# A change to a kernel

A Trainium2 kernel in raw Bass. Each change is traced through the code before it is run; then its result is given, and at the end why.

## The inputs

From the reference program:

~~~python
D_MODEL = 1024
BATCH = 1
SEQ = 256
DEPTH = 1
DEC_BATCH = 8
DEC_SEQ = 8
PAST_LEN = 2048
PAGE_SIZE = 128
S5_WIDTH = D_MODEL // 2
S5_GROUP = 16
S5_NGROUPS = S5_WIDTH // S5_GROUP
S5_STATE = 64
RWKV_WIDTH = D_MODEL - S5_WIDTH
RWKV_HEAD = 64
RWKV_HEADS = RWKV_WIDTH // RWKV_HEAD
RWKV_IN = 4 * RWKV_WIDTH
IN_WIDTH = S5_WIDTH + RWKV_IN
MIX_WIDTH = S5_WIDTH + RWKV_WIDTH
LORA_DECAY = 64
LORA_AAA = 64
LORA_GATE = 128
DECAY_SCALE = 0.6065306597
N_MEM = 256
MEM_HEADS = 4
MEM_HEAD_DIM = D_MODEL // MEM_HEADS
MEM_SCALE = MEM_HEAD_DIM ** -0.5
N_EXPERTS = 32
TOP_K = 4
D_FF = D_MODEL
SWIGLU_LIMIT = 7.0
SWIGLU_ALPHA = 1.702
MOE_BLOCK = 128
RMS_EPS = 1e-5
GN_EPS = 64e-5
kernel_name = "hymba_s5_rwkv7_memxattn_moe_step"
~~~

The reference program's inputs, by name, type and shape:

~~~text
x_prompt: float32 [1, 256, 1024]
x_sample: float32 [8, 8, 1024]
mem_prompt: float32 [1, 256, 1024]
state_s5_re: float32 [1, 8, 32, 64]
state_s5_im: float32 [1, 8, 32, 64]
state_rwkv_shift: float32 [1, 8, 2048]
state_rwkv_wkv: float32 [1, 8, 8, 64, 64]
cache_mem_k: float32 [1, 8, 256, 4, 256]
cache_mem_v: float32 [1, 8, 256, 4, 256]
norm_mix_g: float32 [1, 1024]
w_in: float32 [1, 1024, 2560]
s5_lambda_re: float32 [1, 32, 64]
s5_lambda_im: float32 [1, 32, 64]
s5_log_dt: float32 [1, 32]
s5_b_re: float32 [1, 32, 64, 16]
s5_b_im: float32 [1, 32, 64, 16]
s5_c_re: float32 [1, 32, 16, 64]
s5_c_im: float32 [1, 32, 16, 64]
s5_d: float32 [1, 512]
s5_glu_w: float32 [1, 512, 512]
s5_glu_b: float32 [1, 512]
rwkv_mu: float32 [1, 6, 512]
rwkv_w0: float32 [1, 512]
rwkv_w1: float32 [1, 512, 64]
rwkv_w2: float32 [1, 64, 512]
rwkv_a0: float32 [1, 512]
rwkv_a1: float32 [1, 512, 64]
rwkv_a2: float32 [1, 64, 512]
rwkv_g1: float32 [1, 512, 128]
rwkv_g2: float32 [1, 128, 512]
rwkv_k_k: float32 [1, 512]
rwkv_k_a: float32 [1, 512]
rwkv_r_k: float32 [1, 8, 64]
rwkv_ln_w: float32 [1, 512]
rwkv_ln_b: float32 [1, 512]
w_out: float32 [1, 1024, 1024]
norm_ca_g: float32 [1, 1024]
norm_mem_g: float32 [1, 1024]
w_cq: float32 [1, 1024, 1024]
w_mem_kv: float32 [1, 1024, 2048]
w_co: float32 [1, 1024, 1024]
norm_ffn_g: float32 [1, 1024]
router_w: float32 [1, 1024, 32]
router_b: float32 [1, 32]
ex_w_gu: float32 [1, 32, 1024, 2048]
ex_b_gu: float32 [1, 32, 2048]
ex_w_down: float32 [1, 32, 1024, 1024]
ex_b_down: float32 [1, 32, 1024]
norm_final_g: float32 [1024]
~~~

## The kernel

This version passes the check below. Parts that the changes do not touch are left out, as marked.

~~~python
from contextlib import ExitStack
import numpy as np
import concourse.bass as bass
from concourse import mybir
F32 = mybir.dt.float32
U32 = mybir.dt.uint32
I32 = mybir.dt.int32
ALU = mybir.AluOpType
ACT = mybir.ActivationFunctionType
AX = mybir.AxisListType
P = 128
D = 1024
KT = D // P
TP, NB, TS = 256, 8, 8
T = TP + NB * TS
NM = 256
W5 = 512
CT = W5 // P
GC, NS = 16, 64
BL = 8
NBL = T // BL
PBL = TP // BL
PAIRS = 4
HN = 64
# ... lines 25 to 45 left out
for _name, _n in (("ident", 128), ("ones", 128), ("iota", 128), ("earlier", 128), ("sign", 1), ("ident64", 64), ("onerow", 64),
                  ("headones", 128), ("level", 6 * 64), ("strict", 128), ("incl", 128), ("seqmask", 8), ("carry", T), ("window", T)):
# ... lines 48 to 59 left out
EARLY = 3
PRE = (["in"] * 10 + ["memk"] * 4 + ["glu"] + ["memv"] * 4 + ["out"] * 4 + ["cq"] * 4
# ... lines 62 to 65 left out
def _slots():
    order = [c % EARLY for c in range(MIXER_CHUNKS)]
    free = [s for s in range(EARLY + 1, SLOTS)] + [EARLY] + [order[-EARLY + i] for i in range(EARLY)]
# ... lines 69 to 88 left out
M0 = EARLY * CHUNK
LATE = M0 + CHUNK
ROW = CT * T
RW = [LATE + ROW * i for i in range(12)]
# ... lines 93 to 95 left out
MK, MV, MEMT = (_keep.take(2048) for _ in range(3))
WORK = _keep.at
_w = Regions(WORK)
N1, UWIN, FO, EO, S5O, PWO, UT = (_w.take(n) for n in (KT * T, 8 * T, 1024, 1024, NS5P, 448, CT * (T + 7)))
X0T, YL, KKO, MIX, PEND, SHIFT = (_w.take(n) for n in (T, T, 256, KT * T, 48, 144))
RW += [N1 + ROW * i for i in range(8)]
CAO = RW[10]
# ... lines 103 to 119 left out
YB, HOME_LOAD, GFIN = HOME, 8, HG
assert _w.at <= RX and HTOK >= SMWO + SMW["router_w"][1] and BIAS >= MEMT
LOAD_AT = [EXTRA_AT[EXTRA.index(n)] if c is None else CHUNK * min(EXPERT_SLOT[c:c + 2]) for n, c in enumerate(LOAD_CHUNKS)]
assert all(c is None or abs(EXPERT_SLOT[c] - EXPERT_SLOT[c + 1]) == 1 for c in LOAD_CHUNKS)
assert SCAN + 1024 <= SLOTS * CHUNK and RW[19] + ROW <= X0T and _w.at <= TOTAL
# ... lines 125 to 132 stand in the diff
             ("shares", 1), ("shares", 2), ("gelu", 2), ("c", 3), ("gated", 2), ("blk", 3), ("scan", 3), ("y", 3), ("in", "r3"), ("in", "v0"),
             ("out", 3), ("mix", "r"), ("lora_up", 0), ("in", "v1"), ("memnorm", 0), ("in", "v2"), ("in", "v3"), ("kk", 0), ("gelu", 3),
             ("mix", "v"), ("gated", 3), ("lora_down", 0), ("knorm", 0), ("decays", 0), ("memk", 0), ("decay_exp", 0), ("memk", 1),
             ("memk", 2), ("memk", 3), ("memk", 4), ("memk", 5), ("glu", 0)]
TILES4 = range(4)
GRAM_ORDER = (4, 0, 1, 2, 3)
def rwkv_names():
    yield from [f"t{a}{i}" for i in TILES4 for a in "bvka"]
    yield from [f"g{a}{i}" for i in GRAM_ORDER for a in "bk"]
    yield from [f"y0_{i}" for i in TILES4]
    for lv in range(1, 6):
        for i in TILES4:
# ... lines 145 to 161 left out
def job_names():
    yield from ["pa_x", "u0", "ss_x", "u1", "u2", "u3"]
    for kind, n in MIX_ORDER:
        if kind == "par":
            yield from [f"er{n}", f"ei{n}", f"kk{n}"]
        elif kind == "in":
            yield n
        elif kind == "memsum":
            yield "pa_m"
        elif kind == "memtotal":
            yield "ss_m"
        elif kind == "blk":
# ... lines 174 to 176 left out
        elif kind == "lora_up":
            yield from ["lw", "la", "lg"]
        elif kind == "lora_down":
            yield from [f"{a}{i}" for a in ("dw", "da", "dg") for i in TILES4]
        elif kind == "memk":
            yield f"mk{n}"
        elif kind == "knorm":
            yield from [f"kn{i}" for i in TILES4]
        elif kind == "glu":
# ... lines 186 to 225 left out
        elif name in ROUTER_BANKS:
            bank = ROUTER_BANKS[name]
        elif name in RWKV_JOBS:
# ... lines 229 to 241 left out
def build(nc, a, o):
    with ExitStack() as ctx:
        BIG = ctx.enter_context(nc.sbuf_tensor("big", [P, TOTAL], F32))
        ps = [ctx.enter_context(nc.psum_tensor(f"bank{i}", [P, 512], F32)) for i in range(8)]
        u_dram = nc.dram_tensor("u_windows", [W5 + 1, T], F32)
        sems = {}
        def S(name):
            if name not in sems:
                sems[name] = ctx.enter_context(nc.semaphore(name))
            return sems[name]
# ... lines 252 to 256 left out
        def view(at, *shape, lo=0, hi=P):
            n = int(np.prod(shape))
            v = BIG[lo:hi, at:at + n]
            names = "abcd"[:len(shape)]
            if len(shape) == 1:
                return v
            return v.rearrange(f"p ({' '.join(names)}) -> p {' '.join(names)}", **dict(zip(names, shape)))
        def con(name, lo=0, hi=P):
            at, n = CON[name]
            return BIG[lo:hi, CONO + at:CONO + at + n]
# ... lines 267 to 273 left out
        def over(ap, axis, n):
            v = ap.unsqueeze(axis)
            shape = list(v.shape)
            shape[axis] = n
            return v.to_broadcast(shape)
# ... lines 279 to 299 left out
        memT = view(MEMT, KT, NM)
        m0 = view(M0, CT, NB, HN)
        mkT, mv = view(MK, KT, NM), view(MV, 2, D)
        mix = view(MIX, KT, T)
        uT = view(UT, CT, T + 7)
        uwins = [view(at, 8, T) for at in (UWIN, RW[8])]
        F_r, F_i = (view(FO + 512 * i, PAIRS, P) for i in range(2))
        E_r, E_i = (view(EO + 512 * i, PAIRS, P) for i in range(2))
        ca_r, ca_i = (view(CAO + 1024 * i, PAIRS, BL, 32) for i in range(2))
        pw_r, pw_i = (view(PWO + 144 * i, BL + 1, 16) for i in range(2))
        x0 = view(X0T, 2, PAIRS, NBL)
        kkz = view(KKO, 8, 32)
        R = [view(at, CT, T) for at in RW]
        Rc = [view(at, CT, NC, CH) for at in RW]
        xsq, memsq, rm = view(UWIN, KT, T), view(RW[8], KT, NM), view(MK, NM)
        xg, first_ones = view(RW[4], KT, T), view(MIX, P)
        prj = {"r": R[0], "k": R[1], "v": R[2], "z": R[3]}
        dlt = {"r": R[4], "k": R[5], "v": R[6], "z": R[7]}
        PRJ_ORDER = ("r", "k", "v", "z")
        hidden = {nm: view(RW[8] + i * T, T) for i, nm in enumerate(("dw", "da", "dg"))}
        cbd_r, cbd_i = s5p("cr", 16, 32), s5p("ci", 16, 32)
        xes = [view(SCAN + 320 * i, 2, PAIRS, NBL) for i in range(2)]
        w1, w2 = (view(SCAN + 768 + 64 * i, 2, PAIRS, NB) for i in range(2))
        turn_r, turn_i, rho = view(MV + 1024, PBL, 16), view(MV + 1536, PBL, 16), view(SCAN + 240, 16)
        fade = view(MK + 1536, 16, PBL)
        turned, sums = (view(CAO + 2048 + 256 * i, 2, PAIRS, PBL) for i in range(2))
        cc_r, cc_i = view(RX, 16, GC), view(YL, 16, GC)
        yl = [mix[:, CT + 1 + ct % 3, :] for ct in range(CT)]
# ... lines 328 to 330 left out
        ar = view(RW[10], CT, NC, 2, CH)
# ... lines 332 to 335 left out
        M = view(RW[16], PC, CT, HN)
        um, vm = (view(at, 2, NB // 2 * HN) for at in (RW[0], RW[17]))
        own, seq4 = view(RW[8] + 512, CT, 2, HN), view(RW[8] + 1024, NB // 2)
# ... lines 339 to 365 left out
        prob, sprob = view(PROB, MH, 2, NM), view(SPROB, 2, NM)
# ... lines 367 to 409 left out
        def _(sp):
# ... lines 411 to 413 left out
            sp.dma_start(view(VECO, NVEC), a["vecs"]).then_inc(S("vecs_in"), 16)
            for c in range(NPRE):
                if c == 1:
                    sp.dma_start(view(S5O, NS5P), a["s5p"]).then_inc(S("s5p_in"), 16)
                if c == EARLY:
# ... lines 419 to 425 stand in the diff
                    if SLOT[c] == EARLY:
                        sp.wait_ge(S("wkv_stored"), 16)
                if PREV[c] is not None:
                    computed(sp, LAST_JOB[PREV[c]])
                sp.dma_start(view(SLOT[c] * CHUNK, CHUNK), a["dense"][c]).then_inc(ring_full[SLOT[c]], 16)
# ... lines 431 to 436 left out
            def load(n, e, odd, first=False):
                j, one = n // 2, e * 2 + n % 2
                src = a["w_gu"][one, j * 2 * P:(j + 1) * 2 * P, :].rearrange("(p i) n -> p (i n)", i=2) if j < 4 else \
# ... lines 440 to 445 left out
                sp.dma_start(view(to, 2 * CHUNK), src).then_inc(full, 16)
            def last_loads(it, e, odd, last=False):
                for n in range(8, 12):
# ... lines 449 to 453 left out
                    load(n, e, odd)
            def first_last_loads():
                for n in range(HOME_LOAD + 1, 12):
                    if n % 2:
                        sp.wait_ge(S("load_used"), (n - HOME_LOAD - 1) // 2 + 1)
                    load(n, 0, 0, first=True)
            for n, c in enumerate(LOAD_CHUNKS):
                if n == EXTRA[0]:
# ... lines 462 to 464 left out
                    sp.dma_start(rbias, bass.AP(a["router_b"].tensor, 0, [[0, P], [1, NE]])).then_inc(S("rbias_in"), 16)
# ... lines 466 to 470 left out
                load(n, 0, 0, first=True)
# ... lines 472 to 474 left out
            load(HOME_LOAD, 0, 0, first=True)
# ... lines 476 to 478 left out
            def second_pair():
                for n in range(8):
# ... lines 481 to 488 left out
                    load(n, 1, 1)
                last_loads(1, 1, 1)
            def load_pair(it, e, odd, last=False):
                for n in range(8):
# ... lines 493 to 500 left out
                    load(n, e, odd)
# ... lines 502 to 519 left out
            sp.dma_start(gfin, bass.AP(g, 0, [[0, P], [1, D]])).then_inc(S("gfin_in"), 16)
            for n, h in enumerate((slice(0, CAP), slice(CAP, P))):
                sp.dma_start(gfin2[h, :], bass.AP(g, n * 512, [[0, CAP], [1, 512]])).then_inc(S("gfin_in"), 16)
# ... lines 523 to 534 left out
        def _(pe):
# ... lines 536 to 548 left out
            def partial_sums(job, src, n, ones, ready):
                b = start_job(job)
                for k in range(KT):
                    pe.wait_ge(S(ready), k + 1)
                    last = mm(b[32 * (k % 4):32 * (k % 4) + 32, 0:n], ones[:, 0:32], src[:, k, :], start=(k < 4), stop=(k >= 4))
# ... lines 554 to 558 left out
            def dense(job, w, src, n, kt=KT):
                b = start_job(job)
                for k in range(kt):
                    last = mm(b[:, 0:n], w[:, k, :], src[:, k, :], start=(k == 0), stop=(k == kt - 1))
                end_job(last, job)
            def dense_stream(first, i, job, src, n):
                dense(job, chunk(first + i // 2, 2, KT, P)[:, i % 2], src, n)
            ones, ident, headones = con("ones"), con("ident"), con("headones")
            pe.wait_ge(S("first_ones"), 1)
            partial_sums("pa_x", xsq, T, first_ones, "xsq")
# ... lines 569 to 577 left out
            def s5_params(ct):
                pe.wait_ge(S("s5_f"), ct + 1)
                for nm, src in (("er", F_r), ("ei", F_i)):
                    b = start_job(f"{nm}{ct}")
                    for q in range(PAIRS):
                        last = nc.tensor.transpose(b[:, q * P:(q + 1) * P], src[:, q, :], ident)
                    end_job(last, f"{nm}{ct}")
                b = start_job(f"kk{ct}")
                for q in range(PAIRS):
                    mm(b[:, 32 * q:32 * q + 32], F_r[:, q, :], cbd_r[:, PAIRS * ct + q, :], start=True, stop=False)
                    last = mm(b[:, 32 * q:32 * q + 32], F_i[:, q, :], cbd_i[:, PAIRS * ct + q, :], start=False, stop=True)
                end_job(last, f"kk{ct}")
            def s5_block(ct):
                pe.wait_ge(S("uwin"), (BL - 1) * (ct + 1))
                uwin = uwins[ct % 2]
                stored(pe, f"ei{ct}")
                b = start_job(f"ve{ct}")
                for q in range(PAIRS):
                    for g in range(2):
                        for ri, e in ((0, E_r), (1, E_i)):
                            at = (ri * PAIRS + q) * NBL
                            last = mm(b[64 * g:64 * g + 64, at:at + NBL], e[:, q, 64 * g:64 * g + 64],
                                      uwin[:, 2 * q + g, BL - 1::BL], start=True, stop=True)
                end_job(last, f"ve{ct}")
                stored(pe, f"kk{ct}")
                b = start_job(f"loc{ct}")
                for g in range(2):
                    for q in range(PAIRS):
                        last = mm(b[32 * q:32 * q + 32, 0:T], kkz[:, 2 * q + g, :], uwin[:, 2 * q + g, :],
                                  start=(g == 0), stop=(g == 1))
                end_job(last, f"loc{ct}")
            def s5_out(ct):
# ... lines 610 to 612 left out
                for j in range(BL):
                    for ri, c in ((0, ca_r), (1, ca_i)):
                        for q in range(PAIRS):
                            last = mm(b[32 * q:32 * q + 32, j * NBL:(j + 1) * NBL], c[:, q, BL - 1 - j, :], x0[:, ri, q, :],
                                      start=(ri == 0), stop=(ri == 1))
                end_job(last, f"st{ct}")
            def mem_k(i):
                pe.wait_ge(S("nmem"), KT)
                dense_stream(FIRST["memk"], i, f"mk{i}", memT, NM)
            def fill(job, k):
                b = start_job(job) if k == 0 else ps[JOB[job][0]]
                if job.startswith("mk"):
                    n = int(job[2])
                    ins = mm(b[:, 0:NM], chunk(FIRST["memk"] + n // 2, 2, KT, P)[:, n % 2, k, :], memT[:, k, :],
# ... lines 627 to 633 left out
            def lora_up():
                pe.wait_ge(S("smw_in"), 16)
                pe.wait_ge(S("z_mixed"), 12)
                for job, w, n, src in (("lw", smw("w1", CT, 64), 64, R[4]), ("la", smw("a1", CT, 64), 64, R[5]),
                                       ("lg", smw("g1", CT, P), P, R[6])):
                    b = start_job(job)
                    for k in range(CT):
                        last = mm(b[0:n, 0:T], w[:, k, :], src[:, k, :], start=(k == 0), stop=(k == CT - 1))
                    end_job(last, job)
            def lora_down():
# ... lines 644 to 648 left out
            def head_sums(nm, src, ready=None, each=0):
                for i in TILES4:
# ... lines 651 to 653 left out
                    end_job(mm(b[:, 0:T], headones, src[:, i, :], start=True, stop=True), f"{nm}{i}")
            for kind, n in MIX_ORDER:
                if kind == "in":
                    dense_stream(FIRST["in"] + 2 + 2 * IN_ORDER.index(n[0]), int(n[1]), n, n1, T)
                elif kind == "memsum":
                    pe.wait_ge(S("consts_in"), 16)
                    partial_sums("pa_m", memsq, NM, ones, "memsq")
                elif kind == "memtotal":
                    total_sums("ss_m", "pa_m", rm, ones)
                elif kind == "par":
                    s5_params(n)
                elif kind == "blk":
# ... lines 666 to 668 left out
                elif kind == "lora_up":
                    lora_up()
                elif kind == "lora_down":
                    lora_down()
                elif kind == "memk":
                    mem_k(n)
                elif kind == "knorm":
                    head_sums("kn", R[6], "kk_squares")
                elif kind == "glu":
                    pe.wait_ge(S("s5_gelu"), CT)
                    w = chunk(FIRST["glu"], CT, CT, P)
                    for i in TILES4:
                        dense(f"gl{i}", w[:, i], mix, T, kt=CT)
# ... lines 682 to 684 left out
            for i in TILES4:
                for nm, src in (("b", Rc[6]), ("v", Rc[2]), ("k", Rc[7]), ("a", ar[:, :, :, 0, :])):
                    b = start_job(f"t{nm}{i}")
                    for c in range(NC):
                        for _, h in halves:
                            last = mm(b[h, c * CH:(c + 1) * CH], src[h, i, c, :], con("ident64")[h, :], start=True, stop=True)
                    end_job(last, f"t{nm}{i}")
            for i in GRAM_ORDER:
                for nm, src in (("b", Rc[6]), ("k", Rc[7])):
                    b = start_job(f"g{nm}{i}")
                    for n in range(4):
                        t, c = (i, n) if i < 4 else (n, PC)
                        for _, h in halves:
                            last = mm(b[h, n * P:(n + 1) * P], src[h, t, c, :],
                                      ar[h, t, c, :, :].rearrange("p a b -> p (a b)"), start=True, stop=True)
                    end_job(last, f"g{nm}{i}")
            for i in TILES4:
                pe.wait_ge(S("a_level"), i + 1)
                b = start_job(f"y0_{i}")
                for c in range(NC):
                    for _, h in halves:
                        last = mm(b[h, c * CH:(c + 1) * CH], al[h, i, c, :], con("ident64")[h, :], start=True, stop=True)
# ... lines 707 to 776 left out
            for i in TILES4:
                pe.wait_ge(S("u_sample"), 1)
                b = start_job(f"ys{i}")
                for _, h in halves:
                    mm(b[h, 0:CH], vT[h, i, PC, :], C2[h, i, PC, :], start=True, stop=False)
                    mm(b[h, 0:CH], U[h, i, PC, :], C1[h, i, PC, :], start=False, stop=False)
                    last = mm(b[h, 0:CH], own[h, i, 1, :], con("ident64")[h, :], start=False, stop=True)
# ... lines 784 to 1061 left out
            def last_pair(it, e, r, odd):
# ... lines 1063 to 1128 left out
                for _, part in sides:
                    last = mm(ps[2][part, 0:1], con("ident64"), row_sq[:, 3:4], start=True, stop=True)
# ... lines 1131 to 1133 left out
        def _(act):
            step = Steps(act, "act_steps")
            af = nc.scalar.activation
            def copy(dst, job, src=None):
                b = computed(act, job)
                step.read_out(af(dst, b[:, 0:T] if src is None else src(b), ACT.Identity), job)
            eps_rms, eps_gn = view(EPS, 1), view(EPS + 1, 1)
            def inverse_root(dst, src, scale, eps, signal, job=None):
                ins = af(dst, src, ACT.Ln, scale=scale, **({} if eps is None else {"bias": eps}))
                step.read_out(ins, job) if job else step(ins)
                step(af(dst, dst, ACT.Exp, scale=-0.5), signal)
# ... lines 1145 to 1151 left out
            for k in range(KT):
                act.wait_ge(S(f"x_in{2 * k // KT}"), 16)
                step(af(xsq[:, k, :], xT[:, k, :], ACT.Square), "xsq")
# ... lines 1155 to 1157 left out
            step(af(rho, view(SCAN, 16), ACT.Exp, scale=float(BL)), "s5_rho")
# ... lines 1159 to 1163 left out
            def store_rows(ct):
                stored(act, f"u{ct}")
                to = bass.AP(u_dram, T + ct * P * T, [[T, 8], [8 * T, GC], [1, T]])
                act.dma_start(to, uT[:, ct, 7:]).then_inc(S(f"u_stored{ct}"), 16)
            def load_windows(ct):
                if ct >= 2:
# ... lines 1170 to 1177 stand in the diff
            store_rows(1)
            act.wait_ge(S("mem_in"), 16)
# ... lines 1180 to 1185 stand in the diff
                copy(E_r, f"er{ct}", lambda b: b[:, :].rearrange("p (q n) -> p q n", q=PAIRS))
                copy(E_i, f"ei{ct}", lambda b: b[:, :].rearrange("p (q n) -> p q n", q=PAIRS))
                if ct == 0:
                    act.wait_ge(S("kk_zero"), 1)
                b = computed(act, f"kk{ct}")[:, 0:128].rearrange("p (q n) -> p q n", q=PAIRS)
                dst = view(KKO, PAIRS, 2, 32)
# ... lines 1192 to 1198 stand in the diff
            act.wait_ge(S("consts_in"), 16)
            for kind, n in MIX_ORDER:
                if kind == "in":
                    copy(prj[n[0]][:, int(n[1]), :], n)
                elif kind == "par":
                    s5_params(n)
                elif kind == "load":
                    load_windows(n)
                elif kind == "win":
# ... lines 1208 to 1214 stand in the diff
                    if n >= 2:
                        act.wait_ge(S("s5_x0"), n - 1)
                    else:
                        act.wait_ge(S("s5_tables"), 1)
                    copy(xes[n % 2], f"ve{n}", lambda b: b[:, 0:2 * PAIRS * NBL].rearrange("p (r q n) -> p r q n", r=2, q=PAIRS))
                elif kind == "gelu":
                    act.wait_ge(S("gelu_arg"), n + 1)
                    step(af(mix[:, n, :], mix[:, n, :], ACT.Tanh, scale=float(np.sqrt(2 / np.pi))), "gelu_tanh")
                elif kind == "lora_up":
                    for job, dst, rows, fn in (("lw", hidden["dw"], 64, ACT.Tanh), ("la", hidden["da"], 64, ACT.Identity),
# ... lines 1225 to 1227 left out
                elif kind == "lora_down":
# ... lines 1229 to 1237 left out
                elif kind == "decay_exp":
                    act.wait_ge(S("decay_sums"), 1)
                    step(af(R[12], R[13], ACT.Exp, scale=-DECAY), "decay_exps")
                    step(af(R[9], R[13], ACT.Exp, scale=DECAY), "decay_exps")
                elif kind == "memk":
                    copy(mkT[:, n, :], f"mk{n}", lambda b: b[:, 0:NM])
                elif kind == "knorm":
                    stored(act, "kn3")
                    inverse_root(R[15], R[15], 1.0, None, "kk_norm")
                elif kind == "glu":
                    for i in TILES4:
                        b = computed(act, f"gl{i}")
                        step.read_out(af(view(UWIN, CT, T)[:, i, :], b[:, 0:T], ACT.Sigmoid, scale=0.5, bias=vec("s5_glu_b", i)), f"gl{i}")
# ... lines 1251 to 1291 left out
            for i in TILES4:
                b = computed(act, f"va{i}")
                step.read_out(af(gn[:, i, :], b[:, 0:T], ACT.Ln, scale=1.0 / HN, bias=eps_gn), f"va{i}")
            for i in TILES4:
                step(af(gn[:, i, :], gn[:, i, :], ACT.Exp, scale=-0.5), "gn")
            for n in range(KT):
                stored(act, f"o{n}")
                step(af(nT[:, n, :], xT[:, n, :], ACT.Identity, scale=vec("norm_ca_g", n)), "x1g")
# ... lines 1300 to 1303 left out
            for h in range(MH):
                act.wait_ge(S("neg_max"), h + 1)
                b = computed(act, f"sp{h}")
                for t in range(2):
                    i = 2 * h + t
                    ins = af(prob[:, h, t, :], b[:, t * NM:(t + 1) * NM], ACT.Exp, bias=mx[:, i:i + 1], scale=SCALE, accum_out=sm[:, i:i + 1])
                    step.read_out(ins, f"sp{h}") if t else step(ins)
            for g in range(2):
                act.wait_ge(S("neg_max"), MH + g + 1)
                b, i = computed(act, f"sb{g}"), 8 + g
                step.read_out(af(sprob[:, g, :], b[:, 0:NM], ACT.Exp, bias=mx[:, i:i + 1], scale=SCALE, accum_out=sm[:, i:i + 1]), f"sb{g}")
# ... lines 1315 to 1322 left out
            for g in range(2):
                for half in range(2):
                    b = computed(act, f"ox{g}{half}")[:, :].rearrange("p (n i r) -> p n i r", n=4, i=4)
                    for n in (0, 2):
                        h = (4 * half + n) // 2
                        dst = oT[:, 4 * half + n:4 * half + n + 2, TP + 32 * g:TP + 32 * g + 32].rearrange("p n (i t) -> p n i t", i=4)
                        ins = af(dst, b[:, n:n + 2, :, h * TS:(h + 1) * TS], ACT.Identity)
# ... lines 1330 to 1339 left out
            for h in range(2):
                for t in range(TT):
                    b, rows = computed(act, f"th{t}{h}"), slice(0, tile_rows[t])
                    step.read_out(af(htok[rows, t, h * 512:h * 512 + 512], b[rows, :], ACT.Identity, scale=rxt[rows, t:t + 1]), f"th{t}{h}")
            act.wait_ge(S("top_shifted"), 1)
            step(af(g4, g4, ACT.Exp), "top_exp")
            def copy_row(h, at):
                act.wait_ge(psum_full[5 + h], at)
                af(hrow[:, h * 512:h * 512 + 512], ps[5 + h][:, :], ACT.Identity).then_inc(psum_free[5 + h], 1)
            def copy_xte(h, at):
                bank = (4, 6)[h]
                act.wait_ge(psum_full[bank], at)
                af(xte[:, 4 * h:4 * h + 4, :], ps[bank][:, :].rearrange("p (k c) -> p k c", k=4), ACT.Identity).then_inc(psum_free[bank], 1)
# ... lines 1353 to 1356 left out
            def expert(it, e, r, odd):
                def sigmoid(h):
                    act.wait_ge(psum_free[h], nth(h, "up", it))
                    af(sig, hg, ACT.Sigmoid, scale=ALPHA).then_inc(S("sigmoid"), 1)
                def copy_act(h, bank):
                    act.wait_ge(psum_full[bank], nth(bank, "act", it))
                    af(actT[:, 4 * h:4 * h + 4, :], ps[bank][:, :].rearrange("p (k c) -> p k c", k=4), ACT.Identity).then_inc(psum_free[bank], 1)
                sigmoid(0)
                act.wait_ge(psum_full[4], nth(4, "gates", it))
                af(gtt, ps[4][:, 0:T], ACT.Identity).then_inc(psum_free[4], 1)
# ... lines 1367 to 1373 left out
                for h, bank in enumerate((7, 4)):
                    act.wait_ge(psum_full[bank], nth(bank, "down", it))
                    af(yb[:, h * 512:h * 512 + 512], ps[bank][:, :], ACT.Identity).then_inc(psum_free[bank], 1)
            def last_pair(it, e, r, odd):
# ... lines 1378 to 1381 left out
                af(gtt, ps[4][:, 0:T], ACT.Identity).then_inc(psum_free[4], 1)
                for h in range(2):
                    act.wait_ge(psum_free[h], nth(h, "up", it))
                    af(sig, hg, ACT.Sigmoid, scale=ALPHA).then_inc(S("sigmoid"), 1)
                for h in range(2):
                    act.wait_ge(S("last_act"), h + 1)
                    af(actT[:, 4 * h:4 * h + 4, :], ps[LAST_ACT[h]][:, :].rearrange("p (k c) -> p k c", k=4), ACT.Identity).then_inc(S("last_act_copied"), 1)
                step(af(view(EPS + 2, 1), view(EPS, 1), ACT.Sqrt))
                for h in range(2):
                    act.wait_ge(S("last_down"), h + 1)
                    af(yb[:, h * 512:h * 512 + 512], ps[LAST_DOWN[h]][:, :], ACT.Identity).then_inc(S("last_rows"), 1)
# ... lines 1393 to 1395 left out
                step(af(rxt[:, 0:1], row_sq[:, 2:3], ACT.Sqrt, scale=1.0 / D, bias=first_half[:, 0:1]), "y_sqrt")
                square(3)
                square(4)
                step(af(rxt[:, 1:2], row_sq[:, 4:5], ACT.Sqrt, scale=1.0 / D, bias=first_half[:, 1:2]), "y_sqrt")
                act.wait_ge(S("y_both"), 1)
                step(af(rxt[:, 2:3], ps[2][:, 0:1], ACT.Sqrt, scale=1.0 / D, bias=eps_rms), "y_sqrt")
            all_passes(act, expert, last_pair)
        @block.gpsimd
        def _(pool):
# ... lines 1405 to 1415 left out
            def power(lo, n, src, by):
                (sr, si), (qr, qi) = src, (over(x, 1, n) for x in by)
# ... lines 1418 to 1436 left out
            step(nc.gpsimd.tensor_copy(fade[:, :, 1:], over(rho, 2, PBL - 1)), "s5_tables")
            def advance(dst, src, lr, li):
                a_r = over(lr, 2, NB)
                a_i = over(li, 2, NB)
                step(tt(w1, src, over(a_r, 1, 2), ALU.mult))
                step(tt(w2[:, 0], src[:, 1], a_i, ALU.mult))
                step(tt(w2[:, 1], src[:, 0], a_i, ALU.mult))
# ... lines 1444 to 1446 left out
            def f_matrices(ct):
                computed(pool, f"kk{ct - 1}")
                qs = slice(PAIRS * ct, PAIRS * ct + PAIRS)
                fr, fi = (x.rearrange("p q (j c) -> p q j c", j=BL) for x in (F_r, F_i))
                tmp = view(MK + 1024, PAIRS, BL, GC)
                pr, pi = (over(p[:, 1:BL + 1, qs].rearrange("p j q -> p q j"), 3, GC) for p in (pw_r, pw_i))
                br, bi = (over(s5p(nm, 16, GC)[:, qs, :], 2, BL) for nm in ("br", "bi"))
# ... lines 1454 to 1459 left out
            def scan(ct):
# ... lines 1461 to 1476 left out
            for ct in range(CT):
                scan(ct)
# ... lines 1479 to 1482 left out
        def _(dve):
# ... lines 1484 to 1516 left out
            one_r, one_i = pw_r[:, BL - 1, :], pw_i[:, BL - 1, :]
            step(tt(one_r, t[0], t[3], mul))
            step(tt(one_i, t[0], t[2], mul))
            step(v.memset(pw_r[:, BL, :], 1.0))
            step(v.memset(pw_i[:, BL, :], 0.0))
# ... lines 1522 to 1536 left out
            br, bi = s5p("br", 16, GC), s5p("bi", 16, GC)
            cr, ci = over(t[8], 2, GC), over(t[9], 2, GC)
            m = [view(SCAN + 256 + 256 * i, 16, GC) for i in range(3)]
# ... lines 1540 to 1547 left out
            def cmul(dst, src, by, n, signal=None):
                (dr, di), (sr, si), (qr, qi) = dst, src, by
                qr, qi = over(qr, 1, n), over(qi, 1, n)
# ... lines 1551 to 1561 left out
            step(tt(cc_r, cbd_r[:, :, 0:GC], cbd_r[:, :, GC:], add))
            step(tt(cc_i, cbd_i[:, :, 0:GC], cbd_i[:, :, GC:], add))
            prev = view(VECO + VEC["prev"][0], 4, CT, NB)
            DELTA = R[7]
            def delta(c):
# ... lines 1567 to 1578 left out
            def mixes(c):
                delta(c)
                share(c, prj[c], "rkv".index(c))
            def f_matrices(ct):
                if ct:
                    computed(dve, f"kk{ct - 1}")
                qs = slice(PAIRS * ct, PAIRS * ct + PAIRS)
                shape = "p q (j c) -> p q j c"
                fr, fi = F_r.rearrange(shape, j=BL), F_i.rearrange(shape, j=BL)
                tmp = view(RW[7], PAIRS, BL, GC)
                pr, pi = (over(p[:, 1:BL + 1, qs].rearrange("p j q -> p q j"), 3, GC) for p in (pw_r, pw_i))
                br, bi = (over(s5p(nm, 16, GC)[:, qs, :], 2, BL) for nm in ("br", "bi"))
# ... lines 1591 to 1596 left out
            def c_matrices(ct):
# ... lines 1598 to 1600 left out
                pr, pi = (over(p[:, 0:BL, qs].rearrange("p j q -> p q j"), 3, GC) for p in (pw_r, pw_i))
                cr, ci = (over(c[:, qs, :], 2, BL) for c in (cc_r, cc_i))
                first, other = (view(MV + 512 * i, PAIRS, BL, GC) for i in range(2))
                if ct == 0:
                    dve.wait_ge(S("ca_zero"), 1)
                for dst, x, y, op in ((ca_r, cr, ci, add), (ca_i, ci, cr, sub)):
                    step(tt(first, pr, x, mul))
                    step(tt(other, pi, y, mul))
                    for g in range(2):
                        h = slice(64 * g, 64 * g + 64)
                        step(tt(dst[h, :, :, GC * g:GC * g + GC], first[h], other[h], op), "s5_ca")
            def scan_blocks(ct):
# ... lines 1613 to 1619 left out
                step(tt(turned, xp, over(c, 1, 2), mul))
# ... lines 1621 to 1623 left out
                step(tt(turned[:, 1], turned[:, 1], sums[:, 1], sub))
                for i in range(2):
                    step(v.tensor_tensor_scan(sums[:, i].rearrange(flat), fade[:, qs].rearrange(flat), turned[:, i].rearrange(flat), 0.0, mul, add))
                step(tt(xp, sums, over(c, 1, 2), mul))
                step(tt(turned[:, 0], sums[:, 1], s, mul))
                step(tt(turned[:, 1], sums[:, 0], s, mul))
                step(tt(xp[:, 0], xp[:, 0], turned[:, 0], sub))
                step(tt(xp[:, 1], xp[:, 1], turned[:, 1], add), "s5_scanned")
            def s5_local(ct):
                b = computed(dve, f"loc{ct}")
                step.read_out(stt(yl[ct], uT[:, ct, 7:], vec("s5_d", ct), b[:, 0:T], mul, add), f"loc{ct}")
            def s5_gelu(ct):
                b = computed(dve, f"st{ct}")
                y = yl[ct].rearrange("p (c j) -> p j c", j=BL)
                step.read_out(tt(y, y, b[:, 0:T].rearrange("p (j c) -> p j c", j=BL), add), f"st{ct}")
                z = mix[:, ct, :]
                step(stt(z, yl[ct], 0.044715, yl[ct], mul, mul))
                step(stt(z, z, 1.0, yl[ct], add, mul), "gelu_arg")
            def s5_gated(ct):
                dve.wait_ge(S("gelu_tanh"), ct + 1)
                step(stt(mix[:, ct, :], mix[:, ct, :], 1.0, yl[ct], add, mul), "s5_gelu")
            kk, w, a_, k, r, prod = R[4], R[3], R[7], R[1], R[0], Rc[12]
            def kk_squares():
                computed(dve, "lg")
                for i in TILES4:
                    step(ts(kk[:, i, :], R[1][:, i, :], vec("rwkv_k_k", i), None, mul))
                step(tt(R[6], kk, kk, mul), "kk_squares")
            def decays():
                stored(dve, "dw3")
                for i in TILES4:
                    step(v.tensor_tensor_scan(R[13][:, i, :], con("carry"), R[3][:, i, :], 0.0, mul, add), "decay_sums" if i == 3 else None)
# ... lines 1655 to 1664 left out
                step(tt(kk, kk, R[15], mul))
                step(tt(R[6], kk, a_, mul))
# ... lines 1667 to 1684 left out
            def glu():
                for i in TILES4:
                    stored(dve, f"gl{i}")
                for i in TILES4:
                    step(stt(mix[:, i, :], mix[:, i, :], 0.5, view(UWIN, CT, T)[:, i, :], mul, mul), "s5_gated")
            def mem_norm():
                dve.wait_ge(S("rm"), 1)
                dve.wait_ge(S("mem_in"), 16)
                dve.wait_ge(S("memsq"), KT)
                for k in range(KT):
                    step(stt(memT[:, k, :], memT[:, k, :], vec("norm_mem_g", k), rm, mul, mul), "nmem")
            dve.wait_ge(S("consts_in"), 16)
            for kind, n in MIX_ORDER:
                if kind == "mix":
                    mixes(n)
                elif kind == "delta":
                    delta(n)
                elif kind == "shares":
                    share("z", R[4 + n], 3 + n)
                elif kind == "memnorm":
                    mem_norm()
                elif kind == "f":
                    f_matrices(n)
                elif kind == "c":
                    c_matrices(n)
                elif kind == "y":
                    s5_local(n)
                elif kind == "scan":
                    scan_blocks(n)
                elif kind == "gelu":
                    s5_gelu(n)
                elif kind == "gated":
                    s5_gated(n)
                elif kind == "kk":
                    kk_squares()
                elif kind == "decays":
                    decays()
            keys()
            glu()
            strict, incl = (con(nm).rearrange("p (a n) -> p a n", a=2) for nm in ("strict", "incl"))
            level = con("level").rearrange("p (l n) -> p l n", l=6)
            def a_level(lv, i):
                n = NC if lv < 3 else PC
                step(tt(al[:, i, 0:n], AT[:, i, 0:n], over(level[:, lv], 1, n), mul), "a_level")
            for i in GRAM_ORDER:
                kind, blocks = (0, lambda x: x[:, i, 0:PC]) if i < 4 else (1, lambda x: x[:, :, PC])
                for nm, first, second in (("b", AT, C1), ("k", BT, C2)):
# ... lines 1732 to 1736 left out
                    else:
                        step(tt(blocks(first), b[:, :, 0, :], over(strict[:, kind], 1, 4), mul))
                    step.read_out(tt(blocks(second), b[:, :, 1, :], over(incl[:, kind], 1, 4), mul), f"g{nm}{i}")
            for i in TILES4:
                b = computed(dve, f"y0_{i}")[:, 0:T].rearrange("p (c n) -> p c n", c=NC)
                step.read_out(tt(X[:, i], b, over(con("ident64"), 1, NC), add), f"y0_{i}")
                step(tt(XI[:, i], al[:, i], over(con("ident64"), 1, NC), add))
# ... lines 1744 to 1754 left out
            seq = con("seqmask")
            step(tt(seq4, seq[:, 0:4], seq[:, 4:8], add))
            for i in TILES4:
                tmp = view(RW[8], 2, NB // 2, HN)
                b = computed(dve, f"us{i}")[:, :].rearrange("p (a s n) -> p a s n", a=2, s=NB // 2)
                step.read_out(tt(tmp, b, over(over(seq4, 2, HN), 1, 2), mul), f"us{i}")
# ... lines 1761 to 1765 left out
            for c in range(PC):
# ... lines 1767 to 1770 left out
                scale = over(pend[:, :, c], 2, HN)
                if c:
                    step.read_out(tt(M[:, c], b, M[:, c - 1], add), f"m_{c}")
                    step(tt(M[:, c], M[:, c], scale, mul), "m_ready")
                else:
                    step.read_out(tt(M[:, 0], b, scale, mul), "m_0")
            step(tt(U[:, :, PC], own[:, :, 0], H[:, :, PC], add), "u_sample")
            for i in TILES4:
                if i >= 2:
                    computed(dve, f"sf{i - 2}1")
                for src, dst, signal in ((U, um, None), (vT, vm, "uv_masked")):
                    step(tt(dst[:, i % 2].rearrange("p (s n) -> p s n", s=NB // 2), over(src[:, i, PC], 1, NB // 2), over(seq4, 2, HN), mul), signal)
            for i in TILES4:
# ... lines 1784 to 1786 left out
                step(tt(m0[:, i], m0[:, i], over(pend[:, i, PC:], 2, HN), mul), "m0_done")
# ... lines 1788 to 1791 left out
            for i in TILES4:
# ... lines 1793 to 1796 left out
                step(tt(mix[:, CT + i, :], y, R[5][:, i, :], mul), "mix_ready")
# ... lines 1798 to 1815 left out
            for g in range(2):
                b = computed(dve, f"sb{g}")
                step(v.reduce_max(mx[:, 8 + g:9 + g], b[:, 0:NM], AX.X))
                step(ts(mx[:, 8 + g:9 + g], mx[:, 8 + g:9 + g], -SCALE, None, mul), "neg_max")
            for h in range(MH):
                stored(dve, f"sp{h}")
                step(v.reciprocal(sm[:, 2 * h:2 * h + 2], sm[:, 2 * h:2 * h + 2]))
                step(tt(prob[:, h], prob[:, h], over(sm[:, 2 * h:2 * h + 2], 2, NM), mul), "prob")
# ... lines 1824 to 1827 left out
            ident4 = con("ident").rearrange("p (r e) -> p e r", r=4)
            for n in range(KT):
# ... lines 1830 to 1832 left out
                if n == 2:
# ... lines 1834 to 1838 left out
                    step(cp(biasrow.rearrange("p (s c) -> p s c", s=2), over(pick[:, 0:2], 2, CAP)), "bias_picked")
# ... lines 1840 to 1863 left out
            step(tt(eq4, over(over(con("iota")[:, 0:NE], 1, TOPK), 1, TT), over(idxf[:, :, 0:TOPK], 3, NE), ALU.is_equal))
# ... lines 1865 to 1867 left out
            step(tt(g4, top[:, :, 0:TOPK], over(top[:, :, 0], 2, TOPK), sub), "top_shifted")
            tabt = tab4.rearrange("p n a t s -> p a t n s")
            iota = over(con("iota")[:, 0:CAP], 1, 2 * TT)
# ... lines 1871 to 1873 left out
            step(stt(sel6, iota, 1.0, over(ranks, 2, CAP), add, ALU.is_equal), "selected")
# ... lines 1875 to 1880 left out
            step(tt(g4, g4, over(gsum, 2, TOPK), mul))
            step(tt(eqg, eq4, over(g4, 3, NE), mul))
# ... lines 1883 to 1886 left out
            step(cp(gate4.rearrange("p t (r e) -> p t r e", r=4), over(gate, 2, 4)), "gates")
# ... lines 1888 to 1901 left out
            def expert(it, e, r, odd, last=False):
# ... lines 1903 to 1908 left out
                tt(selg6, sel6, over(weights, 2, CAP), mul).then_inc(S("weighted"), 1)
                dve.wait_ge(S("weighted"), it + 1)
                if last:
                    step(v.memset(wide[:, P:], 0.0))
                    step(cp(wide[:, 0:P], con("ident")), "wide")
                else:
                    chain(cp(cur[:, 0:12], tab.rearrange("p e s -> p (e s)")[:, bass.ds(e * 12 + 12, 12)]))
                    dve.wait_ge(psum_full[6], nth(6, "sum5", it, 1))
                    tt(sel6, iota, over(ranks, 2, CAP), ALU.is_equal).then_inc(S("selected"), 1)
# ... lines 1918 to 1931 left out
                cp(biasrow.rearrange("p (s c) -> p s c", s=2), over(pick[:, bass.ds(e * 2 + 2, 2)], 2, CAP)).then_inc(S("bias_picked"), 1)
# ... lines 1933 to 1990 left out
def _layout(x, np_):
# ... lines 1992 to 1996 left out
    glu = x["s5_glu_w"][0].reshape(4, P, 4, P).transpose(1, 2, 0, 3).reshape(1, P, -1)
# ... lines 1998 to 2055 left out
~~~

## The check

Each version is built for the chip and then run in the instruction-level simulator with its race detector on. The run must end, and the outputs must be finite and agree with the reference within bounds. A version can fail by a data race, a semaphore race, a deadlock, NaN or inf, wrong values, a read of memory that it has not written, or a refusal by the build. The simulator fills memory that was never written with NaN and refuses most reads of bytes that still belong to an earlier tile. The race detector takes semaphore waits and drains, with what follows from them, as order. Queue order serves between TensorE's matmuls and transposes, except in the row-tile case below; on another engine it does not order a compute instruction's write after an earlier compute instruction's read, whatever the distance. It also counts as data races, when nothing orders them, two engines on one PSUM bank and 32-partition quadrant, reads included; two matmuls from different row tiles of one tiling mode into one bank and quadrant; and two Pool instructions in which different Q7 cores both read or both write the same 16 partitions, the cores being counted from each operand's start partition. A wait on an engine's compute instruction covers its earlier compute instructions. Most reads of SBUF or PSUM bytes last written under another tensor's name are refused, padding included.

## Change 1, to the kernel above

~~~diff
--- before.py
+++ after.py
@@ -125,8 +125,8 @@
 def _tiles(kind, name, lo, hi):
     return [(kind, f"{name}{i}" if name else i) for i in range(lo, hi)]
 IN_ORDER = "kzrv"
-MIX_ORDER = [("in", "k0"), ("memsum", 0), ("win", 0), ("in", "k1"), ("f", 0), ("in", "k2"), ("win", 1), ("c", 0), ("in", "k3"),
-             ("par", 0), ("memtotal", 0), ("in", "z0"), ("f", 1), ("blk", 0), ("load", 2), ("memroot", 0), ("par", 1), ("scan", 0), ("y", 0),
+MIX_ORDER = [("in", "k0"), ("memsum", 0), ("win", 0), ("in", "k1"), ("f", 0), ("in", "k2"), ("c", 0), ("in", "k3"),
+             ("par", 0), ("memtotal", 0), ("win", 1), ("in", "z0"), ("f", 1), ("blk", 0), ("load", 2), ("memroot", 0), ("par", 1), ("scan", 0), ("y", 0),
              ("in", "z1"), ("mix", "k"), ("blk", 1), ("load", 3), ("out", 0), ("scan", 1), ("y", 1), ("win", 2), ("in", "z2"), ("c", 1),
              ("win", 3), ("in", "z3"), ("out", 1), ("par", 2), ("gelu", 0), ("gated", 0), ("c", 2), ("in", "r0"), ("delta", "z"),
              ("blk", 2), ("scan", 2), ("y", 2), ("gelu", 1), ("in", "r1"), ("shares", 0), ("gated", 1), ("out", 2), ("par", 3), ("in", "r2"),
@@ -419,7 +419,7 @@
                     sp.dma_start(view(CONO, NCON), a["consts"]).then_inc(S("consts_in"), 16)
                     sp.dma_start(memT, a["memT"]).then_inc(S("mem_in"), 16)
                     sp.dma_start(view(SMWO, NSMW), a["smw"]).then_inc(S("smw_in"), 16)
-                if c == 2 * EARLY:
+                if c == 4 * EARLY:
                     sp.dma_start(m0, a["m0"]).then_inc(S("m0_in"), 16)
                 if SLOT[c] >= EARLY and PREV[c] is None:
                     sp.wait_ge(S("mix_ready"), CT)
@@ -1170,8 +1170,9 @@
                     computed(act, f"loc{ct - 2}")
                 act.wait_ge(S(f"u_stored{ct}"), 16)
                 act.wait_ge(S(f"u_stored{ct - 1}" if ct else "front_stored"), 16)
-                src = bass.AP(u_dram, T + ct * P * T - 7, [[1, BL], [8 * T, GC], [1, 8 * T]])
-                act.dma_start(uwins[ct % 2].rearrange("p g t -> p (g t)"), src).then_inc(S(f"uwin_in{ct % 2}"), 16)
+                for tap in range(BL):
+                    src = bass.AP(u_dram, T + ct * P * T + tap - 7, [[8 * T, GC], [1, 8 * T]])
+                    act.dma_start(uwins[ct % 2][tap * GC:(tap + 1) * GC].rearrange("p g t -> p (g t)"), src).then_inc(S(f"uwin_in{ct % 2}"), 16)
             act.wait_ge(S("u_pad"), 1)
             act.dma_start(bass.AP(u_dram, T - 7, [[7, 1], [1, 7]]), uT[0:1, 0, 0:7]).then_inc(S("front_stored"), 16)
             store_rows(0)
@@ -1180,6 +1181,7 @@
             for k in range(KT):
                 step(af(memsq[:, k, :], memT[:, k, :], ACT.Square), "memsq")
             load_windows(0)
+            load_windows(1)
             store_rows(2)
             store_rows(3)
             def s5_params(ct):
@@ -1192,7 +1194,7 @@
                 step(af(dst[:, :, 0, 0:16], b[:, :, 0:16], ACT.Identity))
                 step.read_out(af(dst[:, :, 1, 16:32], b[:, :, 16:32], ACT.Identity), f"kk{ct}")
             def mask_windows(ct):
-                act.wait_ge(S(f"uwin_in{ct % 2}"), 16 * (ct // 2 + 1))
+                act.wait_ge(S(f"uwin_in{ct % 2}"), 16 * BL * (ct // 2 + 1))
                 w = uwins[ct % 2].rearrange("p g t -> p (g t)")
                 for j in range(BL - 1):
                     step(af(w[:, j::BL], w[:, j::BL], ACT.Identity, scale=con("window")[:, j:j + 1]), "uwin")
@@ -1208,7 +1210,6 @@
                     mask_windows(n)
                 elif kind == "memsum":
                     norm_parts(rm, "m")
-                    load_windows(1)
                 elif kind == "memroot":
                     norm_roots(rm, "m", "rm")
                 elif kind == "blk":
~~~

### Trace

1. The hunks, in order.
- Hunk 1: `("win", 1)` moves in `MIX_ORDER` from after `("in", "k2")` to after `("memtotal", 0)`. It touches ScalarE's order, `uwins[1]` and the semaphore `uwin`.
- Hunk 2: the DMA into `m0` (`M0`, semaphore `m0_in`) moves from `c == 6` to `c == 12` in the SP loop.
- Hunk 3: `load_windows` issues 8 DMAs of 16 partitions in place of one of 128, each adding 16 to `uwin_in{ct % 2}`.
- Hunks 4 and 6: `load_windows(1)` moves from the `memsum` branch to directly after `load_windows(0)`.
- Hunk 5: `mask_windows` waits for `16 * BL * (ct // 2 + 1)`.

2. Hunk 3, addresses. The old source `[[1, BL], [8 * T, GC], [1, 8 * T]]` at offset `T + ct * P * T - 7` gives partition 16·tap + c the run starting at offset + tap + 2560·c. The new source starts at `T + ct * P * T + tap - 7`, steps 2560 over 16 rows, and lands in partitions `tap * GC:(tap + 1) * GC`. The mapping is identical.
- First trip, ct = 0, tap = 0: the start is 313, the first of the 7 elements covered by `front_stored`.
- ct = 1, tap = 3: the start is 320 + 40960 − 4 = 41276, inside tile 0's last row, covered by `u_stored0`.
- Last trip, ct = 3, tap = 7: the start is 320 + 122880 = 123200 and the end is 123200 + 15·2560 + 2560 = 164160 = 513·320, exactly the size of `u_dram`.

The eight destinations are disjoint partition ranges, both sides are fp32, and dim 0 is the partition. Bounds and legality close.

3. Hunks 3 and 5, counts. Loads 0 and 1 bring `uwin_in0` and `uwin_in1` to 128 each, and masks 0 and 1 wait for 128. Loads 2 and 3 bring them to 256, and masks 2 and 3 wait for 256. Can load 2's increments meet mask 0's wait? Load 2 is issued after `computed(act, "loc0")`. That job follows `pe.wait_ge(S("uwin"), 7)` in `s5_block(0)`, which follows mask 0 and its wait for 128. Load 3 follows `loc1` and so mask 1. Each wait is for the full total in flight, so no semaphore race arises.

4. Hunk 1, counts and cycles. Masks still run in the order 0, 1, 2, 3, so `uwin` reaches 7, 14, 21, 28 against `(BL - 1) * (ct + 1)`. `("win", 1)` still precedes `("blk", 1)`. It now follows ScalarE's `par 0`, which needs `s5_f` from `f 0` on VectorE and the TensorE jobs `er0`, `ei0`, `kk0`; none of these waits on `uwin`. `job_names` yields nothing for `win` in the printed branches, so the bank assignment stays. No cycle forms here.

5. Hunks 4 and 6, what the moved load writes. `uwins = [view(at, 8, T) for at in (UWIN, RW[8])]` makes `uwins[1]` columns `RW[8]` to `RW[8] + 2560` on all 128 partitions. `memsq` is `view(RW[8], KT, NM)`, columns `RW[8]` to `RW[8] + 2048`. All of `memsq` lies inside `uwins[1]`.
- Writer of `memsq`: ScalarE, `step(af(memsq[:, k, :], memT[:, k, :], ACT.Square), "memsq")` for k = 0..7.
- Reader: TensorE in the `memsum` branch, `partial_sums("pa_m", memsq, NM, ones, "memsq")`. Trip k waits `memsq >= k + 1` and reads columns 256k to 256k + 256.

6. What ordered the load before the change? It stood after `norm_parts(rm, "m")` in ScalarE's `memsum` branch, the place in `MIX_ORDER` of job `pa_m`. The body of `norm_parts` is left out. Whatever wait it holds for `pa_m` no longer precedes the load, since the call now comes later on the queue.

7. What orders it now? From `u_pad` on, and besides those of its own `memsq` steps, the waits ScalarE passes before the eight DMAs of `load_windows(1)` are `u_pad`, `stored(act, "u0")`, `stored(act, "u1")`, `mem_in`, `u_stored0`, `front_stored` and `u_stored1`. The guard `computed(act, f"loc{ct - 2}")` applies only for `ct >= 2`. Is any of these downstream of `pa_m`? The job order is `pa_x, u0, ss_x, u1, u2, u3, k0, pa_m`. Jobs `u0` and `u1` come before `pa_m` on TensorE, so a wait on them covers nothing of it. `u_stored0` and `u_stored1` are DMA completions that follow only those jobs. `mem_in` is an input load. Nothing puts the DMA after the matmuls of `pa_m`.

8. Is the reverse order present, with TensorE reading after the DMA? TensorE waits for `consts_in` and `memsq`. The eighth `memsq` increment comes from an activation issued before `load_windows(1)`, and no wait on `uwin_in1` precedes `pa_m`. The Trainium skill's "Trainium Architecture — The Big Picture" states that engines run in parallel and synchronize only through semaphores. The DMA write of columns `RW[8]` to `RW[8] + 2048` and the eight matmul reads of the same bytes are therefore unordered in both directions, which is a data race.

9. The likely timing. TensorE must still run `u2`, `u3` and the eight matmuls of `k0` before `pa_m`. ScalarE issues the load as soon as `u_stored1` arrives. If the DMA lands first, `pa_m` sums window data in place of squares and `rm` is wrong. Both names are views of the one tensor `big`, so no refusal by tensor name arises. The race between DMA and TensorE comes before any output is compared.

10. `load_windows(0)` is unmoved and writes `UWIN`, which aliases `xsq`. `xsq` was read by `pa_x`, the first TensorE job. `stored(act, "u0")` comes through the later job `u0`, and a wait on an engine's compute instruction covers its earlier compute instructions. That access is ordered.

11. Hunk 2. `PRE` has 10 `in` chunks followed by 4 `memk`, so `c == 12` exists in the loop. `m0` lies at `M0 = EARLY * CHUNK`, which is slot 3. A chunk enters that slot only after `mix_ready` and `wkv_stored`. Could the later issue hang? The DMA at `c == 12` stands before that trip's own waits. It follows the `computed(sp, LAST_JOB[PREV[c]])` waits of c up to 11, which are last users of `in` chunks 0 to 8 under `c % EARLY`. The printed uses of `m0` lie in the RWKV part after the `MIX_ORDER` loop. The waits on `m0_in` are left out, and the printed lines show no cycle. This hunk adds no finding.

12. Weighing. The build has no new space, and its operands are legal. Counts and addresses in hunks 3 and 5 agree. The moved `load_windows(1)` overwrites `memsq` with no semaphore path to or from job `pa_m`, and that gap exists on every schedule. Wrong or non-finite values in `rm` would only follow from it. A hang from hunk 2 is not supported by the printed lines. The forecast is a data race on `RW[8]` between the window DMA and TensorE's reads of `memsq`.

Verdict before the run: it fails with a data race (chance of passing: 3 in 100).

### Result

The version failed with a data race.

~~~text
RaceCondition: Single-core race (core 0)
WRITE(big) without proper synchronization with prior op READ(big) which is PE instruction #50, but this WRITE is only synchronized with PE instructions through #25. The current op is SDMA packets on HWDGE queue of Activation (qActDynamicHW) engines 0,1,2,3,4,5,6,7,8,9,10,11,12,13,14,15 (#11 on engine 0).
Prior Instruction I-851 :  PE Matmult wait:S[memsq]>=1 out=[dt.float32@bank7_set:[[512, 32], [1, 256]]] in=[dt.float32@big_set+18432:[[53200, 128], [1, 256]], dt.float32@big_set+27484:[[53200, 128], [1, 32]]] start_tensor_calc=True stop_tensor_calc=False tile_size=(128, 32) tile_position=(0, 0) 
Current Instruction I-6185 : ACT DMACopy wait:S[u_stored0]>=16 out=[dt.float32@big_set+18432:[[53200, 16], [1, 2560]]] in=[dt.float32@u_windows_set+41273:[[2560, 16], [1, 2560]]] queue=qActDynamicHW mode=Copy oob_is_err=True cce_op=AluOpType.bypass single_packet=False ant_dge_precooked=True  update:S[uwin_in1]+=16
~~~

## Trying a fix

Steps 7 and 8 found it: `I-6185` is tap 0 of `load_windows(1)` (source 41273), writing from 18432 where `I-851`, `pa_m`'s first matmul, reads `memsq`. PE #50 lies beyond #25. The moved call is the fault, so it returns behind `norm_parts(rm, "m")`.

~~~diff
--- before.py
+++ after.py
@@ -1182,5 +1182,4 @@
                 step(af(memsq[:, k, :], memT[:, k, :], ACT.Square), "memsq")
             load_windows(0)
-            load_windows(1)
             store_rows(2)
             store_rows(3)
@@ -1211,4 +1210,5 @@
                 elif kind == "memsum":
                     norm_parts(rm, "m")
+                    load_windows(1)
                 elif kind == "memroot":
                     norm_roots(rm, "m", "rm")
~~~

The load again follows `norm_parts`, which likely waits for `pa_m`, as in the passing kernel. The eight per-tap DMAs, the wait for 128 per load, the later `win 1` and the later `m0` load stay. The call still precedes `mask_windows(1)`, so the count can be reached. What remains is a second fault in the kept hunks, which the early stop could have hidden, such as an unseen use of `m0`; addresses and totals agree, so that risk is small. Chance of passing: 90 in 100.

The patched version passed the check.

The run confirms that the patched version, not run on a chip, passes. The patch cures the fault by restoring the call's old place, and gives up the early issue of `load_windows(1)`. The eight-DMA load, the later `("win", 1)` and the `c == 4 * EARLY` load passed together; no run tested any of them alone. That `norm_parts` waits for `pa_m` was marked as likely, since its body is left out.

## Why change 1 failed

The rule is the check's: a DMA's write must be ordered after the engines' earlier compute accesses of its bytes, by semaphore waits or drains and what follows from them. Here the earlier reads are on another engine, and no such order led from them to the DMA. Before the change, the load's place behind `norm_parts(rm, "m")` protected these lines, likely through a wait there on `pa_m`; the body is left out.

A chip is exposed too (not run): the Trainium skill's "Trainium Architecture — The Big Picture" says engines synchronize only through semaphores, so the DMA can replace the squares before they are summed, corrupting `rm`.

The trace in hindsight. Steps 5 and 7 decided it, and both hold: step 5 found `memsq` inside `uwins[1]` at `RW[8]`, and step 7 found no wait before the load that follows `pa_m`. The message bears out step 2's addressing for ct = 1, tap 0. Step 6 rested on the left-out body of `norm_parts`, step 4 on left-out branches of `job_names`, and step 11 on the left-out waits on `m0_in`. The patched version keeps the `c == 4 * EARLY` move, the eight-DMA load with its counts and the later `("win", 1)`, and its pass agrees with steps 3, 4 and 11 that these bring no fault.

To carry over. When a load is moved earlier on a queue in a kernel that aliases views of one SBUF tensor, list every name whose columns overlap the destination, and check that the waits or drains still ahead of the load order it after the earlier reads and writes of each, those of the issuing engine included.
